# Earlier start of the next head's decay step in the gated delta rule: release conditions on TensorE and GpSimd, and the order of GpSimd's work

A Trainium2 kernel in raw Bass, reviewed for correctness before it was run.

## The reference

~~~python
import jax, jax.numpy as jnp
from jax import lax
import numpy as np
import math
D_MODEL = 1024
BATCH = 1
SEQ = 512
DEPTH = 1
SB_HEADS = 8
SB_HEAD_DIM = 64
SB_WIDTH = SB_HEADS * SB_HEAD_DIM
SB_BLOCK = 128
GDN_HEADS = 4
GDN_HEAD_DIM = 128
GDN_WIDTH = GDN_HEADS * GDN_HEAD_DIM
GDN_CHUNK = 64
CONV_K = 4
EPS = 1e-6
SPLIT_SIZES = (3 * SB_WIDTH, SB_WIDTH, 3 * GDN_WIDTH, GDN_WIDTH, GDN_HEADS, GDN_HEADS, D_MODEL, D_MODEL)
N_IN = 3 * SB_WIDTH + SB_WIDTH + 3 * GDN_WIDTH + GDN_WIDTH + 2 * GDN_HEADS + 2 * D_MODEL
def rms_norm(x, w):
    xf = x.astype(jnp.float32)
    y = xf * lax.rsqrt(jnp.mean(xf * xf, axis=-1, keepdims=True) + EPS)
    return (y * w.astype(jnp.float32)).astype(x.dtype)
def l2_normalize(x):
    return x * lax.rsqrt(jnp.sum(x * x, axis=-1, keepdims=True) + EPS)
def split_heads(t, n_heads, head_dim):
    b, s, _ = t.shape
    return t.reshape(b, s, n_heads, head_dim).transpose(0, 2, 1, 3)
def merge_heads(t):
    b, h, s, d = t.shape
    return t.transpose(0, 2, 1, 3).reshape(b, s, h * d)
def stick_breaking_attention(q, k, v):
    seq = q.shape[2]
    scale = SB_HEAD_DIM ** -0.5
    outs = []
    for blk in range(seq // SB_BLOCK):
        t0 = blk * SB_BLOCK
        t1 = t0 + SB_BLOCK
        qb = q[:, :, t0:t1].astype(jnp.float32)
        kb = k[:, :, :t1].astype(jnp.float32)
        vb = v[:, :, :t1].astype(jnp.float32)
        z = jnp.einsum('bhqd,bhkd->bhqk', qb, kb) * scale
        q_pos = t0 + jnp.arange(SB_BLOCK)[:, None]
        k_pos = jnp.arange(t1)[None, :]
        causal = k_pos < q_pos
        log_keep = jnp.where(causal, -jax.nn.softplus(z), 0.0)
        suffix = lax.cumsum(log_keep, axis=3, reverse=True) - log_keep
        log_a = jax.nn.log_sigmoid(z) + suffix
        a = jnp.where(causal, jnp.exp(log_a), 0.0)
        outs.append(jnp.einsum('bhqk,bhkd->bhqd', a, vb))
    return jnp.concatenate(outs, axis=2).astype(q.dtype)
def causal_depthwise_conv(x, w):
    channels = x.shape[-1]
    return lax.conv_general_dilated(
        x, w[:, None, :].astype(x.dtype), window_strides=(1,), padding=[(CONV_K - 1, 0)],
        dimension_numbers=('NWC', 'WIO', 'NWC'), feature_group_count=channels)
def gated_delta_rule_chunked(q, k, v, g, beta):
    b, h, seq, dk = q.shape
    dv = v.shape[-1]
    c = GDN_CHUNK
    n = seq // c
    q = q * dk ** -0.5
    q = q.reshape(b, h, n, c, dk)
    k = k.reshape(b, h, n, c, dk)
    v = v.reshape(b, h, n, c, dv)
    beta = beta.reshape(b, h, n, c)
    g = jnp.cumsum(g.reshape(b, h, n, c), axis=-1)
    idx = jnp.arange(c)
    lower_incl = idx[:, None] >= idx[None, :]
    strict = idx[:, None] > idx[None, :]
    decay = jnp.exp(jnp.where(lower_incl, g[..., :, None] - g[..., None, :], -jnp.inf))
    kk = jnp.einsum('bhnid,bhnjd->bhnij', k, k)
    m = jnp.where(strict, beta[..., :, None] * kk * decay, 0.0)
    rhs = jnp.concatenate([v * beta[..., None], k * (beta * jnp.exp(g))[..., None]], axis=-1)
    sol = lax.linalg.triangular_solve(m, rhs, left_side=True, lower=True, unit_diagonal=True)
    u = sol[..., :dv]
    w = sol[..., dv:]
    intra = jnp.where(lower_incl, jnp.einsum('bhnid,bhnjd->bhnij', q, k) * decay, 0.0)
    def step(state, inp):
        q_c, k_c, u_c, w_c, g_c, intra_c = inp
        v_new = u_c - jnp.einsum('bhcd,bhde->bhce', w_c, state)
        o = (jnp.einsum('bhcd,bhde->bhce', q_c * jnp.exp(g_c)[..., None], state)
             + jnp.einsum('bhij,bhje->bhie', intra_c, v_new))
        g_last = g_c[..., -1:]
        state = (state * jnp.exp(g_last)[..., None]
                 + jnp.einsum('bhcd,bhce->bhde', k_c * jnp.exp(g_last - g_c)[..., None], v_new))
        return state, o
    chunk_first = lambda t: jnp.moveaxis(t, 2, 0)
    xs = tuple(chunk_first(t) for t in (q, k, u, w, g, intra))
    state0 = jnp.zeros((b, h, dk, dv), jnp.float32)
    _, o = lax.scan(step, state0, xs)
    return jnp.moveaxis(o, 0, 2).reshape(b, h, seq, dv)
def hybrid_layer(x, pre_w, post_w, w_in, conv_w, a_log, dt_bias, gdn_norm_w,
                 w_branch_sb, w_branch_gdn, w_out):
    f32 = jnp.float32
    h = rms_norm(x, pre_w)
    proj = h @ w_in
    points = [int(p) for p in np.cumsum(SPLIT_SIZES)[:-1]]
    sb_qkv, sb_gate, gdn_qkv, gdn_gate, gdn_a, gdn_b, merge_sb, merge_gdn = jnp.split(proj, points, axis=-1)
    q_sb, k_sb, v_sb = [split_heads(t, SB_HEADS, SB_HEAD_DIM) for t in jnp.split(sb_qkv, 3, axis=-1)]
    o_sb = merge_heads(stick_breaking_attention(q_sb, k_sb, v_sb)) * jax.nn.silu(sb_gate)
    gdn_qkv = jax.nn.silu(causal_depthwise_conv(gdn_qkv, conv_w))
    q_g, k_g, v_g = [split_heads(t, GDN_HEADS, GDN_HEAD_DIM).astype(f32) for t in jnp.split(gdn_qkv, 3, axis=-1)]
    q_g = l2_normalize(q_g)
    k_g = l2_normalize(k_g)
    g = (-jnp.exp(a_log.astype(f32)) * jax.nn.softplus(gdn_a.astype(f32) + dt_bias.astype(f32))).transpose(0, 2, 1)
    beta = jax.nn.sigmoid(gdn_b.astype(f32)).transpose(0, 2, 1)
    o_g = gated_delta_rule_chunked(q_g, k_g, v_g, g, beta)
    o_g = merge_heads(rms_norm(o_g, gdn_norm_w)).astype(x.dtype) * jax.nn.silu(gdn_gate)
    merged = (jax.nn.sigmoid(merge_sb) * (o_sb @ w_branch_sb)
              + jax.nn.sigmoid(merge_gdn) * (o_g @ w_branch_gdn))
    y = merged @ w_out
    return x + rms_norm(y, post_w)
def first_inputs(seed: int = 0) -> dict:
    key = jax.random.key(seed)
    ks = jax.random.split(key, 12)
    f32 = jnp.float32
    def normal(k, shape, scale):
        return jax.random.normal(k, shape, f32) * scale
    x = normal(ks[0], (BATCH, SEQ, D_MODEL), 1.0)
    pre_norm_w = 1.0 + normal(ks[1], (DEPTH, D_MODEL), 0.05)
    post_norm_w = 1.0 + normal(ks[2], (DEPTH, D_MODEL), 0.05)
    w_in = normal(ks[3], (DEPTH, D_MODEL, N_IN), D_MODEL ** -0.5)
    conv_w = normal(ks[4], (DEPTH, CONV_K, 3 * GDN_WIDTH), CONV_K ** -0.5)
    a_log = jnp.log(jax.random.uniform(ks[5], (DEPTH, GDN_HEADS), f32, minval=0.5, maxval=16.0))
    dt = jnp.exp(jax.random.uniform(ks[6], (DEPTH, GDN_HEADS), f32,
                                    minval=math_log(0.001), maxval=math_log(0.1)))
    dt_bias = dt + jnp.log(-jnp.expm1(-dt))
    gdn_norm_w = 1.0 + normal(ks[7], (DEPTH, GDN_HEAD_DIM), 0.05)
    w_branch_sb = normal(ks[8], (DEPTH, SB_WIDTH, D_MODEL), SB_WIDTH ** -0.5)
    w_branch_gdn = normal(ks[9], (DEPTH, GDN_WIDTH, D_MODEL), GDN_WIDTH ** -0.5)
    w_out = normal(ks[10], (DEPTH, D_MODEL, D_MODEL), D_MODEL ** -0.5)
    return {"x": x, "pre_norm_w": pre_norm_w, "post_norm_w": post_norm_w, "w_in": w_in,
            "conv_w": conv_w, "a_log": a_log, "dt_bias": dt_bias, "gdn_norm_w": gdn_norm_w,
            "w_branch_sb": w_branch_sb, "w_branch_gdn": w_branch_gdn, "w_out": w_out}
def math_log(v):
    return float(np.log(v))
def first_block(x, pre_norm_w, post_norm_w, w_in, conv_w, a_log, dt_bias, gdn_norm_w,
              w_branch_sb, w_branch_gdn, w_out):
    for layer in range(DEPTH):
        x = hybrid_layer(x, pre_norm_w[layer], post_norm_w[layer], w_in[layer], conv_w[layer],
                         a_log[layer], dt_bias[layer], gdn_norm_w[layer],
                         w_branch_sb[layer], w_branch_gdn[layer], w_out[layer])
    return x
DIFF_HEADS = 4
DIFF_HEAD_DIM = 64
DIFF_WIDTH = DIFF_HEADS * 2 * DIFF_HEAD_DIM
FOX_HEADS = 8
FOX_HEAD_DIM = 64
FOX_WIDTH = FOX_HEADS * FOX_HEAD_DIM
MIX_WIDTH = DIFF_WIDTH + FOX_WIDTH
IN_COLS = 3 * DIFF_WIDTH + 3 * FOX_WIDTH + FOX_HEADS
D_FF = 4 * D_MODEL
N_BUCKETS = 32
MAX_DISTANCE = 128
Q_BLOCK = 128
NEG = -1e30
def rmsnorm(x, g):
    xf = x.astype(jnp.float32)
    y = xf * lax.rsqrt(jnp.mean(xf * xf, axis=-1, keepdims=True) + EPS)
    return (y * g.astype(jnp.float32)).astype(x.dtype)
def t5_bucket(dist):
    max_exact = N_BUCKETS // 2
    d = jnp.maximum(dist, 1).astype(jnp.float32)
    large = max_exact + (jnp.log(d / max_exact) / math.log(MAX_DISTANCE / max_exact)
                         * (N_BUCKETS - max_exact))
    large = jnp.minimum(large.astype(jnp.int32), N_BUCKETS - 1)
    return jnp.where(dist < max_exact, dist, large)
def token_mixer(h, w_in, b_f, lam_q1, lam_k1, lam_q2, lam_k2, subln_g, rel_bias, lambda_init):
    B, S, _ = h.shape
    proj = h @ w_in
    o = 0
    dq = proj[..., o:o + DIFF_WIDTH].reshape(B, S, 2 * DIFF_HEADS, DIFF_HEAD_DIM); o += DIFF_WIDTH
    dk = proj[..., o:o + DIFF_WIDTH].reshape(B, S, 2 * DIFF_HEADS, DIFF_HEAD_DIM); o += DIFF_WIDTH
    dv = proj[..., o:o + DIFF_WIDTH].reshape(B, S, DIFF_HEADS, 2 * DIFF_HEAD_DIM); o += DIFF_WIDTH
    fq = proj[..., o:o + FOX_WIDTH].reshape(B, S, FOX_HEADS, FOX_HEAD_DIM); o += FOX_WIDTH
    fk = proj[..., o:o + FOX_WIDTH].reshape(B, S, FOX_HEADS, FOX_HEAD_DIM); o += FOX_WIDTH
    fv = proj[..., o:o + FOX_WIDTH].reshape(B, S, FOX_HEADS, FOX_HEAD_DIM); o += FOX_WIDTH
    f_logit = proj[..., o:o + FOX_HEADS].astype(jnp.float32) + b_f.astype(jnp.float32)
    cum = jnp.cumsum(jax.nn.log_sigmoid(f_logit), axis=1)
    cum_k = jnp.transpose(cum, (0, 2, 1))
    lam = (jnp.exp(jnp.sum(lam_q1.astype(jnp.float32) * lam_k1.astype(jnp.float32)))
           - jnp.exp(jnp.sum(lam_q2.astype(jnp.float32) * lam_k2.astype(jnp.float32)))
           + lambda_init)
    dist_bias = rel_bias[t5_bucket(jnp.arange(S))]
    kpos = jnp.arange(S)
    nb = S // Q_BLOCK
    def to_blocks(a):
        return jnp.swapaxes(a.reshape(B, nb, Q_BLOCK, *a.shape[2:]), 0, 1)
    def block(args):
        i, qd, qf, cq = args
        qpos = i * Q_BLOCK + jnp.arange(Q_BLOCK)
        rel = qpos[:, None] - kpos[None, :]
        causal = rel >= 0
        sd = jnp.einsum('bqhd,bkhd->bhqk', qd, dk).astype(jnp.float32) * (DIFF_HEAD_DIM ** -0.5)
        bias = jnp.transpose(dist_bias[jnp.maximum(rel, 0)], (2, 0, 1)).astype(jnp.float32)
        sd = sd.reshape(B, DIFF_HEADS, 2, Q_BLOCK, S) + bias[:, None]
        pd = jax.nn.softmax(jnp.where(causal, sd, NEG), axis=-1)
        ad = pd[:, :, 0] - lam * pd[:, :, 1]
        od = jnp.einsum('bhqk,bkhe->bqhe', ad.astype(dv.dtype), dv)
        od = rmsnorm(od, subln_g) * (1.0 - lambda_init)
        sf = jnp.einsum('bqhd,bkhd->bhqk', qf, fk).astype(jnp.float32) * (FOX_HEAD_DIM ** -0.5)
        sf = sf + jnp.transpose(cq, (0, 2, 1))[..., :, None] - cum_k[..., None, :]
        pf = jax.nn.softmax(jnp.where(causal, sf, NEG), axis=-1)
        of = jnp.einsum('bhqk,bkhd->bqhd', pf.astype(fv.dtype), fv)
        return jnp.concatenate([od.reshape(B, Q_BLOCK, DIFF_WIDTH),
                                of.reshape(B, Q_BLOCK, FOX_WIDTH)], axis=-1)
    out = lax.map(block, (jnp.arange(nb), to_blocks(dq), to_blocks(fq), to_blocks(cum)))
    return jnp.swapaxes(out, 0, 1).reshape(B, S, MIX_WIDTH)
def second_inputs(seed: int = 0) -> dict:
    key = jax.random.key(seed)
    ks = jax.random.split(key, 20)
    f32 = jnp.float32
    nrm = lambda k, shape, s: jax.random.normal(k, shape, f32) * s
    return {
        "x": jax.random.normal(ks[0], (BATCH, SEQ, D_MODEL), f32),
        "ln_attn_pre": 1.0 + nrm(ks[1], (DEPTH, D_MODEL), 0.05),
        "w_in": nrm(ks[2], (DEPTH, D_MODEL, IN_COLS), D_MODEL ** -0.5),
        "b_f": 2.0 + nrm(ks[3], (DEPTH, FOX_HEADS), 0.1),
        "lam_q1": nrm(ks[4], (DEPTH, DIFF_HEAD_DIM), 0.1),
        "lam_k1": nrm(ks[5], (DEPTH, DIFF_HEAD_DIM), 0.1),
        "lam_q2": nrm(ks[6], (DEPTH, DIFF_HEAD_DIM), 0.1),
        "lam_k2": nrm(ks[7], (DEPTH, DIFF_HEAD_DIM), 0.1),
        "subln_g": 1.0 + nrm(ks[8], (DEPTH, 2 * DIFF_HEAD_DIM), 0.05),
        "rel_bias": nrm(ks[9], (N_BUCKETS, DIFF_HEADS), 0.5),
        "w_out": nrm(ks[10], (DEPTH, MIX_WIDTH, D_MODEL), MIX_WIDTH ** -0.5),
        "ln_attn_post": 1.0 + nrm(ks[11], (DEPTH, D_MODEL), 0.05),
        "ln_mlp_pre": 1.0 + nrm(ks[12], (DEPTH, D_MODEL), 0.05),
        "w_up": nrm(ks[13], (DEPTH, D_MODEL, D_FF), D_MODEL ** -0.5),
        "w_down": nrm(ks[14], (DEPTH, D_FF, D_MODEL), D_FF ** -0.5),
        "ln_mlp_post": 1.0 + nrm(ks[15], (DEPTH, D_MODEL), 0.05),
    }
def second_block(x, ln_attn_pre, w_in, b_f, lam_q1, lam_k1, lam_q2, lam_k2, subln_g, rel_bias,
              w_out, ln_attn_post, ln_mlp_pre, w_up, w_down, ln_mlp_post):
    for l in range(DEPTH):
        lambda_init = 0.8 - 0.6 * math.exp(-0.3 * l)
        h = rmsnorm(x, ln_attn_pre[l])
        mix = token_mixer(h, w_in[l], b_f[l], lam_q1[l], lam_k1[l], lam_q2[l], lam_k2[l],
                          subln_g[l], rel_bias, lambda_init)
        x = x + rmsnorm(mix @ w_out[l], ln_attn_post[l])
        h = rmsnorm(x, ln_mlp_pre[l])
        u = jnp.square(jax.nn.relu(h @ w_up[l]))
        x = x + rmsnorm(u @ w_down[l], ln_mlp_post[l])
    return x
def setup_inputs(seed=0):
    out = dict(first_inputs(seed))
    for name, value in second_inputs(seed + 1).items():
        if name != "x":
            out[name + "_2"] = value
    return out
def reference(
    x, pre_norm_w, post_norm_w, w_in, conv_w, a_log, dt_bias, gdn_norm_w, w_branch_sb,
    w_branch_gdn, w_out, ln_attn_pre_2, w_in_2, b_f_2, lam_q1_2, lam_k1_2, lam_q2_2, lam_k2_2,
    subln_g_2, rel_bias_2, w_out_2, ln_attn_post_2, ln_mlp_pre_2, w_up_2, w_down_2,
    ln_mlp_post_2,
):
    x = first_block(
        x, pre_norm_w, post_norm_w, w_in, conv_w, a_log, dt_bias, gdn_norm_w, w_branch_sb,
        w_branch_gdn, w_out,
    )
    return second_block(
        x, ln_attn_pre_2, w_in_2, b_f_2, lam_q1_2, lam_k1_2, lam_q2_2, lam_k2_2, subln_g_2,
        rel_bias_2, w_out_2, ln_attn_post_2, ln_mlp_pre_2, w_up_2, w_down_2, ln_mlp_post_2,
    )
_drawn_inputs = setup_inputs
def setup_inputs(seed=0):
    import zlib
    import numpy as np
    out = dict(_drawn_inputs(seed))
    spreads = {}
    factors = {'b_f_2': 39.216, 'lam_q1_2': 26.158, 'lam_k1_2': 2.782, 'lam_q2_2': 8.0, 'lam_k2_2': 8.0}
    for name, (base, spread) in spreads.items():
        noise = np.random.default_rng([zlib.crc32(name.encode()), seed]).standard_normal(out[name].shape)
        drawn = base * np.exp(spread * noise) if base else spread * noise
        out[name] = __import__('jax').numpy.asarray(drawn.astype(out[name].dtype))
    for name, factor in factors.items():
        out[name] = (out[name] * factor).astype(out[name].dtype)
    return out
~~~

## The kernel before

This version passed the check below.

Parts that the change does not touch are left out, as marked.

~~~python
import numpy as np
import concourse.bass as bass
from concourse import mybir
F32 = mybir.dt.float32
F32R = mybir.dt.float32r
BF16 = mybir.dt.bfloat16
ALU = mybir.AluOpType
ACT = mybir.ActivationFunctionType
AXX = mybir.AxisListType.X
P = 128
T, D = 512, 1024
NT, KT = T // P, D // P
KB = 1024
EPS = 1e-6
NEG = -1e30
LAM_INIT = 0.8 - 0.6 * float(np.exp(-0.3 * 0))
MATS = ["ident", "upper", "after", "negtri", "ones", "negones", "causal", "before", "notbefore"]
LEVELS = 7
SLABS_A = 0
SLABS_MERGE = 32
SLABS_BRANCH = 48
SLABS_OUT = 56
SLABS_B = 64
SLABS_OUT2 = 88
SLABS_UP = 96
SLABS_DOWN = 128
SLABS_END = 160
A_COLS = [2048, 2560, 3072, 0, 512, 1024, 1536, 3584]
B_COLS = [0, 512, 1024, 1536, 2048, 2560]
MERGE0 = 4104
OUT2_K = (0, 4, 2, 6)
PARTS = ((0, 0), (0, 1), (1, 0))
# ... lines 33 to 59 left out
class Memory:
    def __init__(self, nc):
# ... lines 62 to 105 left out
        self.banks = [nc.alloc_psum_tensor(f"bank{b}", [P, T], F32).ap() for b in range(8)]
# ... lines 107 to 120 left out
        self.skew = nc.dram_tensor("skew", (4, P * 384 + 128), F32, kind="Internal").ap()
# ... lines 122 to 164 left out
class Signals:
    def __init__(self, nc):
# ... lines 167 to 187 left out
        self.inv, self.lev_c, self.lev_ps, self.lev_y, self.lev_zero = one("inv"), one("lev_c"), one("lev_ps"), one("lev_y"), one("lev_zero")
        self.state_ps, self.state, self.w_set = one("state_ps"), one("state"), one("w_set")
        self.o_sum, self.o_dve, self.o_act, self.ogd_lo = one("o_sum"), one("o_dve"), one("o_act"), one("ogd_lo")
        self.sb_qk, self.sb_T, self.sb_v = one("sb_qk"), one("sb_T"), one("sb_v")
        self.sb_z, self.sb_act, self.sb_l, self.sb_la, self.sb_cs, self.sb_av = (
# ... lines 193 to 199 left out
        self.d_ps, self.d_act, self.d_max, self.d_w, self.d_o = two("d_ps"), two("d_act"), two("d_max"), two("d_w"), two("d_o")
        self.d_rstd, self.d_n, self.d_mT, self.d_mhi, self.d_mix = one("d_rstd"), one("d_n"), one("d_mT"), one("d_mhi"), one("d_mix")
        self.f_qk, self.f_vT, self.f_v = one("f_qk"), one("f_vT"), one("f_v")
        self.f_cps, self.f_c, self.f_ps, self.f_dve, self.f_act = two("f_cps"), two("f_c"), two("f_ps"), two("f_dve"), two("f_act")
        self.f_mT, self.f_mhi, self.f_mix = one("f_mT"), one("f_mhi"), one("f_mix")
        self.relu, self.u_sq, self.u_hi, self.u_lo = two("relu"), one("u_sq"), four("u_hi"), four("u_lo")
        self.out = one("out_stored")
def v4(x):
    return x.rearrange("p (c f) -> p c f", c=4)
def over4(m):
    return m.unsqueeze(1).broadcast_to([P, 4, P])
def along(c4):
    return c4.unsqueeze(2).broadcast_to([P, 4, P])
def chunk(x, c):
    return x[:, c * P:(c + 1) * P]
def by_level(x, l):
    return x.rearrange("p (cb two w) -> p cb two w", two=2, w=1 << l)
def sync_program(nc, t, out, m, s):
    sp = nc.sync
    w1, w2 = t["w_in"], t["w_in_2"]
    for j in range(NT):
        sp.dma_start(m.x1[:, j, :], t["x"][0, j * P:(j + 1) * P, :]).then_inc(s.x_in[j], 16)
    sp.dma_start(m.consts[:, 0, :], t["shape_consts"][:, 0:P]).then_inc(s.rows_in, 16)
    row = 0
    for name, n in (("conv_w", 48), ("pre_norm_w", 8), ("ln_attn_pre_2", 8), ("ln_mlp_pre_2", 8), ("gdn_norm_w", 1)):
        src = t[name]
        flat = src.rearrange("a i (n c) -> (a i n) c", c=P) if len(src.shape) == 3 else src.rearrange("a (n c) -> (a n) c", c=P)
        sp.dma_start(m.stage[row:row + n, :], flat).then_inc(s.rows_in, 16)
        row += n
    def begin(n):
        if n >= 4:
            sp.wait_ge(s.slab_lo[n % 4], n // 4)
    def columns(w, c0, k0):
        return w[0].rearrange("(k p) n -> p k n", p=P)[:, k0:k0 + 4, c0:c0 + P]
    def raw_k8(n):
        return m.raw_ring[:, n % 4, :].rearrange("p (k n) -> p k n", k=8)
    def tall(n, low, high, c0, high_k0):
        begin(n)
        sp.dma_start(raw_k8(n)[:, 0:4, :], columns(low, c0, 0)).then_inc(s.filled[n % 4], 16)
        sp.dma_start(raw_k8(n)[:, 4:8, :], columns(high, c0, high_k0)).then_inc(s.filled[n % 4], 16)
    def wide(n, w, k0, c0):
        begin(n)
        rows = w[0].rearrange("(k p) n -> p k n", p=P)
        slot = m.raw_ring[:, n % 4, :].rearrange("p (k n) -> p k n", k=2)
        for j in range(2):
            sp.dma_start(slot[:, j, :], rows[:, k0 + j, c0:c0 + 512]).then_inc(s.filled[n % 4], 16)
    for n in range(32):
        i, c = divmod(n, 8)
        tall(SLABS_A + n, w1, w1, A_COLS[c] + i * P, 4)
        if n == 1:
            sp.dma_start(m.wab.rearrange("p (k n) -> p k n", k=8),
                         w1[0].rearrange("(k p) n -> p k n", p=P)[:, :, 4096:4104]).then_inc(s.wab_in, 16)
            sp.dma_start(m.consts[:, 1:17, :].rearrange("p a b -> p (a b)"), t["shape_consts"][:, P:]).then_inc(s.mats_in, 16)
            sp.dma_start(m.dtb, t["dt_bias"][0].partition_broadcast(P)).then_inc(s.small_in, 16)
            sp.dma_start(m.alog, t["a_log"][0].partition_broadcast(P)).then_inc(s.small_in, 16)
            sp.dma_start(m.bfb, t["b_f_2"][0].partition_broadcast(P)).then_inc(s.small_in, 16)
            sp.dma_start(m.hot, t["bias_consts"][:, 0:384]).then_inc(s.small_in, 16)
            sp.dma_start(m.rel, t["rel_bias_2"]).then_inc(s.small_in, 16)
            for v, name in zip(m.lam_v, ("lam_q1_2", "lam_k1_2", "lam_q2_2", "lam_k2_2")):
                sp.dma_start(v, t[name][0].partition_broadcast(P)).then_inc(s.small_in, 16)
    for n in range(16):
        tall(SLABS_MERGE + n, w1, w1, MERGE0 + n * P, 4)
    for n in range(8):
        tall(SLABS_BRANCH + n, t["w_branch_sb"], t["w_branch_gdn"], n * P, 0)
    for n in range(8):
        half, kk = divmod(n, 4)
        wide(SLABS_OUT + n, t["w_out"], 2 * kk, half * 512)
    for n in range(24):
        i, c = divmod(n, 6)
        tall(SLABS_B + n, w2, w2, B_COLS[c] + i * P, 4)
    for n in range(8):
        half, kk = divmod(n, 4)
        wide(SLABS_OUT2 + n, t["w_out_2"], 2 * kk if half else OUT2_K[kk], half * 512)
    for n in range(32):
        tall(SLABS_UP + n, t["w_up_2"], t["w_up_2"], n * P, 4)
    for n in range(32):
        half, kk = divmod(n, 16)
        wide(SLABS_DOWN + n, t["w_down_2"], 2 * kk, half * 512)
    for j in range(NT):
        for half in range(2):
            f = slice(512 * half, 512 * half + 512)
            sp.wait_ge(s.rows, 5 * (8 + j) + half + 4)
            sp.dma_start(out[0, j * P:(j + 1) * P, f], m.x1[:, j, f]).then_inc(s.out, 16)
    sp.wait_ge(s.out, 16 * 2 * NT)
def tensor_program(nc, m, s):
    pe = nc.tensor
    banks, mat = m.banks, m.mat
    ident = mat["ident"]
    def warm(bank, us):
        for _ in range(int(us * 2400 / (4 * T))):
            pe.matmul(bank, ident, over4(ident), start=True, stop=True)
    class Tall:
        def __init__(self, slab, tiles, bank_free, k_ready=None):
            self.slab, self.tiles, self.bank_free, self.k_ready, self.at = slab, tiles, bank_free, k_ready, 0
        def to(self, end):
            while self.at < end:
                tile, term = divmod(self.at, 24)
                k, part = divmod(term, 3)
                n, bank = self.slab + tile, banks[tile % 2]
                if term == 0:
                    pe.wait_ge(s.slab_lo[n % 4], n // 4 + 1)
                    self.bank_free(tile)
                if tile == 0 and part == 0 and self.k_ready is not None:
                    pe.wait_ge(s.hT_lo, self.k_ready + k + 1)
                a, b = PARTS[part]
                p = pe.matmul(bank, m.slab_k8(n % 4)[:, a, k, :], m.hT[:, b, k, :], start=term == 0, stop=term == 23)
                if term == 23:
                    p.then_inc(s.slab_done[n % 4], 1)
                self.at += 1
        def rest(self):
            self.to(24 * self.tiles)
    def norm_transposes(scr, r):
        norm_banks = (2, 3, 4, 5, 6, 7, 1)
        pe.wait_ge(s.n_scaled, 4 * (r + 1))
        for k in range(KT):
            b = norm_banks[k % 7]
            if k == 7:
                pe.wait_ge(s.hT_lo, 8 * r + 1)
            for j in range(NT):
                p = pe.transpose(chunk(banks[b], j), scr[:, j, k * P:(k + 1) * P], ident)
            p.then_inc(s.n_T, 1)
    def narrow(w, acc):
        for k in range(KT):
            for part, (a, b) in enumerate(PARTS):
                p = pe.matmul(acc[0:8, :], w[:, a, k, :], m.hT[:, b, k, :], start=k == 0 and part == 0, stop=k == KT - 1 and part == 2)
        return p
    def narrow_rows(sums, acc):
        for j in range(NT):
            p = pe.transpose(acc[:, j * 8:(j + 1) * 8], sums[:, j * P:(j + 1) * P], ident[0:8, 0:8])
        return p
    pe.wait_ge(s.rows_in, 16 * 6)
    pe.transpose(banks[2][:, 0:73], m.stage[0:73, :], ident[0:73, 0:73]).then_inc(s.cols_T, 1)
    warm(banks[3], 5.2)
    pe.wait_ge(s.cols, 1)
    norm_transposes(m.scr, 0)
    def tile_a_free(first):
        def wait(tile):
            if (first + tile) // 2:
                pe.wait_ge(s.tile_a[tile % 2], (first + tile) // 2)
        return wait
    tiles = Tall(SLABS_A, 8, tile_a_free(0), 0)
    tiles.to(85)
    pe.wait_ge(s.small_dve, 1)
    narrow(m.wab_s.rearrange("p two (k n) -> p two k n", k=8), banks[5]).then_inc(s.small_pe, 1)
    tiles.to(93)
    pe.wait_ge(s.small_dve, 10)
    narrow_rows(m.ab_sums, banks[6]).then_inc(s.small_pe, 1)
    tiles.to(98)
    pe.wait_ge(s.small_dve, 9)
    pe.wait_ge(s.hT_lo, 8)
    for h in range(4):
        p = pe.matmul(banks[2 + h][:, 0:384], m.relb[:, h, :], m.hot, start=True, stop=True)
        if h == 3:
            p.then_inc(s.small_pe, 1)
    pe.wait_ge(s.small_dve, 18)
    gb = banks[7].rearrange("p (a n) -> p a n", a=8)
    for n, name in enumerate(("upper", "after", "ones")):
        p = pe.matmul(gb[:, n, 0:16].rearrange("p (h c) -> p h c", h=4), mat[name], m.gates[:, :, 0, :], start=True, stop=True)
    p.then_inc(s.small_pe, 1)
    tiles.rest()
    qT, kT, bv, bk, kd, qg, intra, MT, Ca, Cb, X, XT, PP, misc, tmp, gate = m.gbuf
    S = misc[:, 0:P]
    Cs, CX = (Ca, Cb), (PP, tmp)
    def delta_decay(i):
        if i:
            pe.wait_ge(s.ogd_lo, i)
        else:
            pe.wait_ge(s.small_act, 11)
            pe.wait_ge(s.small_act, 14)
        pe.wait_ge(s.decay_in, 5 * i + 1)
        pe.matmul(banks[5], mat["after"], Ca, start=True, stop=True)
        pe.matmul(banks[7], mat["ones"], Ca, start=True, stop=True).then_inc(s.delta_ps, 1)
    def delta_decay_rows(i):
        pe.wait_ge(s.decay_in, 5 * i + 2)
        pe.matmul(banks[6], mat["upper"], Cb, start=True, stop=True).then_inc(s.delta_ps, 1)
    def delta_q_sum(i):
        pe.wait_ge(s.qk_sq, 2 * i + 1)
        pe.wait_ge(s.decay_exp, 3 * i + 1)
        pe.matmul(banks[5], mat["ones"], tmp, start=True, stop=True).then_inc(s.delta_ps, 1)
    def delta_k_sum(i):
        pe.wait_ge(s.qk_sq, 2 * i + 2)
        pe.wait_ge(s.decay_exp, 3 * i + 2)
        pe.matmul(banks[6], mat["ones"], XT, start=True, stop=True).then_inc(s.delta_ps, 1)
    def delta_v_rows(i):
        pe.wait_ge(s.v_dve, 2 * i + 2)
        pe.wait_ge(s.decay_exp, 3 * i + 3)
        for c in range(4):
            p = pe.transpose(chunk(banks[7], c), chunk(PP, c), ident)
        p.then_inc(s.delta_ps, 1)
    def delta_gram(i):
        pe.wait_ge(s.qk_norm, 3 * i + 2)
        for c in range(4):
            p = pe.matmul(chunk(banks[5], c), chunk(kT, c), chunk(kT, c), start=True, stop=True)
        p.then_inc(s.delta_ps, 1)
        for c in range(4):
            p = pe.matmul(chunk(banks[6], c), chunk(kT, c), chunk(qT, c), start=True, stop=True)
        p.then_inc(s.delta_ps, 1)
        pe.wait_ge(s.qk_norm, 3 * i + 3)
        for c in range(4):
            p = pe.transpose(chunk(banks[7], c), chunk(kT, c), ident)
        p.then_inc(s.delta_ps, 1)
        pe.wait_ge(s.gram_set, 2 * i + 1)
        for c in range(4):
            p = pe.transpose(chunk(banks[5], c), chunk(X, c), ident)
        p.then_inc(s.delta_ps, 1)
    def delta_level_first(i, l):
        C, w = Cs[l % 2], 1 << l
        pe.wait_ge(s.lev_c, 6 * i + l)
        if l == 1:
            pe.wait_ge(s.inv, 15 * i + 4)
        else:
            pe.wait_ge(s.inv, 15 * i + 2 * l + 2)
        for c in range(4):
            o = banks[5][:, c * 64:(c + 1) * 64].rearrange("p (b w) -> p b w", w=w)
            p = pe.matmul(o, chunk(C, c), by_level(chunk(X, c), l)[:, :, 0, :], start=True, stop=True)
        p.then_inc(s.lev_ps, 1)
    def delta_level_second(i, l):
        Y, w = CX[l % 2], 1 << l
        pe.wait_ge(s.lev_y, 6 * i + l)
        pe.wait_ge(s.lev_zero, 6 * i + l)
        if l == 1:
            pe.wait_ge(s.bk_kd, 2 * (i + 1))
            pe.wait_ge(s.gram_set, 2 * i + 2)
        for c in range(4):
            o = banks[6][:, c * 64:(c + 1) * 64].rearrange("p (b w) -> p b w", w=w)
            p = pe.matmul(o, chunk(Y, c), by_level(chunk(XT, c), l)[:, :, 1, :], start=True, stop=True)
        if l < LEVELS - 1:
            for c in range(4):
                o = banks[7][:, c * 64:(c + 1) * 64].rearrange("p (b w) -> p b w", w=w)
                p = pe.matmul(o, chunk(XT, c), by_level(chunk(Y, c), l)[:, :, 0, :], start=True, stop=True)
        p.then_inc(s.lev_ps, 1)
    def delta_solve(i):
        pe.wait_ge(s.inv, 15 * (i + 1))
        for c in range(4):
            p = pe.matmul(chunk(banks[5], c), chunk(XT, c), chunk(bv, c), start=True, stop=True)
        p.then_inc(s.state_ps, 1)
        for c in range(4):
            p = pe.matmul(chunk(banks[7], c), chunk(bk, c), chunk(XT, c), start=True, stop=True)
        p.then_inc(s.state_ps, 1)
    def delta_from_state(i, c):
        pe.wait_ge(s.state, 7 * i + 2 * c)
        pe.wait_ge(s.w_set, i + 1)
        pe.matmul(banks[5][:, 0:P], chunk(Cb, c), S, start=True, stop=True).then_inc(s.state_ps, 1)
        pe.wait_ge(s.qg, i + 1)
        pe.matmul(chunk(banks[7], c), S, chunk(qg, c), start=True, stop=False)
    def delta_chunk(i, c):
        pe.wait_ge(s.state, 7 * i + 2 * c + 1)
        pe.wait_ge(s.w_set, i + 1)
        p = pe.matmul(chunk(banks[7], c), chunk(Ca, c), chunk(intra, c), start=c == 0, stop=True)
        if c < 3:
            pe.matmul(banks[6][:, 0:P], chunk(kd, c), chunk(Ca, c), start=True, stop=True).then_inc(s.state_ps, 1)
        else:
            p.then_inc(s.state_ps, 1)
    def delta_o_sum(i):
        pe.wait_ge(s.o_act, 4 * i + 1)
        pe.matmul(banks[5], mat["ones"], tmp, start=True, stop=True).then_inc(s.o_sum, 1)
    qc, kc, vn, La, Lb, pa, pb, Csa, Csb, sgate = m.sbuf
    def stick_v_rows(i):
        if i:
            pe.wait_ge(s.osb_dve, 2 * i)
        else:
            pe.wait_ge(s.small_act, 11)
        pe.wait_ge(s.tile_a[1], 4 * i + 3)
        for c in range(4):
            p = pe.transpose(chunk(banks[4], c), m.rawsb[:, 2, c * P:(c + 1) * P], ident)
        p.then_inc(s.sb_T, 1)
    def stick_z(i, h, j):
        bank, hp, w = banks[2 + h], slice(64 * h, 64 * h + 64), T - P * j
        if j == 3:
            pe.wait_ge(s.sb_qk, 2 * i + 2)
            pe.wait_ge(s.sb_v, i + 1)
        else:
            pe.wait_ge(s.sb_act[h], 16 * i + 4 * (3 - j))
        pe.matmul(bank[:, 0:w], kc[hp, j * P:(j + 1) * P], qc[hp, j * P:T], start=True, stop=True).then_inc(s.sb_z[h], 1)
    def stick_log(i, h, j):
        bank, w = banks[2 + h], T - P * j
        L, C = (La, Lb)[h], (Csa, Csb)[h]
        pe.wait_ge(s.sb_l[h], 8 * i + 2 * (4 - j))
        if j < 3:
            pe.wait_ge(s.sb_cs[h], 5 * i + 2 * (3 - j) - 1)
        pe.matmul(bank[:, 0:P], m.ident_b, m.notbefore_b, start=False, stop=True, skip_group_check=True)
        p = pe.matmul(bank[:, 0:w], mat["negtri"], L[:, 0:w], start=False, stop=True, skip_group_check=True)
        if j < 3:
            p = pe.matmul(bank[:, P:w], mat["negones"], C[:, (j + 1) * P:T], start=False, stop=True, skip_group_check=True)
        p.then_inc(s.sb_la[h], 1)
    def stick_av(i, h, j):
        hp, w = slice(64 * h, 64 * h + 64), T - P * j
        a = (pa, pb)[h]
        pe.wait_ge(s.sb_act[h], 16 * i + 4 * (4 - j))
        pe.matmul(banks[4][hp, j * P:T], vn[:, j * P + 64 * h:j * P + 64 * h + 64], a[:, 0:w],
                  start=j == 3, stop=True, skip_group_check=True).then_inc(s.sb_av[h], 1)
    for i in range(3):
        tiles = Tall(SLABS_A + 8 * (i + 1), 8, tile_a_free(8 * (i + 1)))
        tiles.to(6)
        delta_decay(i)
        tiles.to(16)
        delta_decay_rows(i)
        tiles.to(41)
        delta_q_sum(i)
        stick_v_rows(i)
        tiles.to(65)
        stick_z(i, 0, 3)
        stick_z(i, 1, 3)
        delta_k_sum(i)
        delta_v_rows(i)
        tiles.to(78)
        stick_log(i, 0, 3)
        stick_log(i, 1, 3)
        tiles.to(80)
        delta_gram(i)
        stick_z(i, 0, 2)
        stick_av(i, 0, 3)
        stick_z(i, 1, 2)
        stick_av(i, 1, 3)
        tiles.to(98)
        delta_level_first(i, 1)
        stick_log(i, 0, 2)
        stick_log(i, 1, 2)
        delta_level_second(i, 1)
        stick_z(i, 0, 1)
        stick_av(i, 0, 2)
        stick_z(i, 1, 1)
        stick_av(i, 1, 2)
        delta_level_first(i, 2)
        tiles.to(105)
        delta_level_second(i, 2)
        tiles.to(110)
        delta_level_first(i, 3)
        stick_log(i, 0, 1)
        stick_log(i, 1, 1)
        delta_level_second(i, 3)
# ... lines 531 to 651 left out
    pe.wait_ge(s.osb_dve, 8)
    pe.wait_ge(s.ogd_lo, 4)
    for c in range(8):
        n = SLABS_BRANCH + c
# ... lines 656 to 724 left out
    DIFF_T = ((3, 0), (2, 1))
# ... lines 726 to 1005 left out
def scalar_program(nc, t, m, s):
# ... lines 1007 to 1092 left out
    CX = (PP, tmp)
# ... lines 1094 to 1129 left out
    def delta_w(i):
        act.wait_ge(s.state_ps, 9 * i + 2)
        act.copy(Cb, banks[7]).then_inc(s.w_set, 1)
    def delta_out(i):
        act.wait_ge(s.o_dve, 3 * i + 1)
        act.activation(tmp, X, ACT.Square).then_inc(s.o_act, 1)
        act.wait_ge(s.o_sum, i + 1)
        act.activation(tmp, banks[5], ACT.Ln, bias=m.eps_c, scale=1.0 / P).then_inc(s.o_act, 1)
        act.wait_ge(s.o_act, 4 * i + 2)
        act.activation(tmp, tmp, ACT.Exp, scale=-0.5).then_inc(s.o_act, 1)
    def delta_out_high(i):
        act.wait_ge(s.o_dve, 3 * i + 3)
        act.copy(m.ogd[:, 0, i, :], X).then_inc(s.o_act, 1)
    qc, kc, vn, La, Lb, pa, pb, Csa, Csb, sgate = m.sbuf
    def stick_v(i):
# ... lines 1145 to 1348 left out
    DIFF_T = ((3, 0), (2, 1))
# ... lines 1350 to 1510 left out
def vector_program(nc, t, m, s):
# ... lines 1512 to 1568 left out
    S = misc[:, 0:P]
    CX = (PP, tmp)
    def delta_begin(i):
        if i:
            dve.wait_ge(s.ogd_lo, i)
        else:
            dve.wait_ge(s.skew_out, 64)
# ... lines 1576 to 1625 left out
    def delta_u(i):
        dve.wait_ge(s.state_ps, 9 * i + 1)
        dve.tensor_copy(Ca, banks[5]).then_inc(s.state, 1)
    def delta_state(i, c):
        dve.wait_ge(s.state_ps, 9 * i + 2 * c + 3)
        if c == 0:
            dve.wait_ge(s.qg, i + 1)
            dve.tensor_copy(S, banks[6][:, 0:P]).then_inc(s.state, 1)
        else:
            dve.scalar_tensor_tensor(S, S, m.gates[:, i, 4, c:c + 1], banks[6][:, 0:P], ALU.mult, ALU.add).then_inc(s.state, 1)
        dve.wait_ge(s.state_ps, 9 * i + 2 * c + 4)
        dve.tensor_tensor(chunk(Ca, c + 1), chunk(Ca, c + 1), banks[5][:, 0:P], ALU.subtract).then_inc(s.state, 1)
    def delta_out(i):
        dve.wait_ge(s.state_ps, 9 * i + 9)
        dve.tensor_copy(X, banks[7]).then_inc(s.o_dve, 1)
        dve.wait_ge(s.o_act, 4 * i + 3)
        dve.scalar_tensor_tensor(X, X, m.gnw_col, tmp, ALU.mult, ALU.mult).then_inc(s.o_dve, 1)
        dve.wait_ge(s.o_dve, 3 * i + 2)
        dve.tensor_tensor(X, X, gate, ALU.mult).then_inc(s.o_dve, 1)
    def delta_out_low(i):
        dve.wait_ge(s.o_act, 4 * i + 4)
        dve.tensor_tensor(m.ogd[:, 1, i, :], X, m.ogd[:, 0, i, :].bitcast(F32), ALU.subtract).then_inc(s.ogd_lo, 1)
    qc, kc, vn, La, Lb, pa, pb, Csa, Csb, sgate = m.sbuf
    def stick_qk(i):
# ... lines 1650 to 1833 left out
    DIFF_T = ((3, 0), (2, 1))
# ... lines 1835 to 1888 left out
        dve.wait_ge(s.f_ps[h], 12 * i + 3 * t_ + 1)
        if t_ == 0:
            dve.wait_ge(s.f_c[h], i + 1)
        else:
            dve.wait_ge(s.f_ps[h], 12 * i + 3 * t_)
        dve.tensor_tensor_reduce(out=fox_rows[2 * h][:, 0:w], in0=banks[6 + h][:, 0:w], in1=fox_rows[2 * h + 1][:, 0:w], scale=1.0,
                                 scalar=-3.0e38, op0=ALU.add, op1=ALU.max, accum_out=mx).then_inc(s.f_dve[h], 1)
        dve.wait_ge(s.f_dve[h], at + 1)
        dve.tensor_scalar(mx, mx, -1.0, None, ALU.mult).then_inc(s.f_dve[h], 1)
    def fox_recip(i, h, t_):
        st = stat[:, 16 + 4 * h:20 + 4 * h]
        dve.wait_ge(s.f_act[h], 8 * i + 2 * t_ + 1)
        dve.reciprocal(st[:, 2:3], st[:, 1:2]).then_inc(s.f_dve[h], 1)
    def fox_o(i, h, t_):
        st = stat[:, 16 + 4 * h:20 + 4 * h]
        dve.wait_ge(s.f_ps[h], 12 * i + 3 * t_ + 3)
        dve.wait_ge(s.f_dve[h], 16 * i + 4 * t_ + 3)
        dve.tensor_scalar(of_[:, t_ * P + 64 * h:t_ * P + 64 * h + 64], banks[6 + h][:, 0:64], st[:, 2:3], None, ALU.mult).then_inc(s.f_dve[h], 1)
    def fox_mix(i):
        dve.wait_ge(s.f_mhi, i + 1)
        dve.tensor_tensor(m.mix[:, 1, 4 + i, :], banks[7], m.mix[:, 0, 4 + i, :].bitcast(F32), ALU.subtract).then_inc(s.f_mix, 1)
    for i in range(3):
        heads_qk(i)
        diff_max(i, 0, 0, 0, 2)
        diff_max(i, 0, 0, 1, 3)
        diff_max(i, 1, 0, 0, 4)
        diff_max(i, 1, 0, 1, 5)
        diff_weights(i, 0, 0)
        fox_max(i, 0, 0)
        diff_weights(i, 1, 0)
        fox_max(i, 1, 0)
        fox_recip(i, 0, 0)
        fox_recip(i, 1, 0)
        fox_o(i, 0, 0)
        fox_o(i, 1, 0)
        fox_max(i, 0, 1)
        fox_max(i, 1, 1)
        fox_recip(i, 0, 1)
        fox_recip(i, 1, 1)
        diff_o(i, 0, 0, 3)
        diff_o(i, 1, 0, 5)
        fox_o(i, 0, 1)
        fox_o(i, 1, 1)
        diff_max(i, 0, 1, 0, 2)
        diff_max(i, 0, 1, 1, 3)
        diff_weights(i, 0, 1)
        diff_max(i, 1, 1, 0, 4)
        diff_max(i, 1, 1, 1, 5)
        diff_weights(i, 1, 1)
        fox_max(i, 0, 2)
        fox_max(i, 1, 2)
        fox_recip(i, 0, 2)
        fox_recip(i, 1, 2)
        diff_o(i, 0, 1, 3)
        fox_o(i, 0, 2)
        fox_o(i, 1, 2)
        diff_o(i, 1, 1, 5)
        fox_max(i, 0, 3)
        fox_max(i, 1, 3)
        fox_recip(i, 0, 3)
        fox_recip(i, 1, 3)
        diff_norm(i)
        diff_mix(i, 4)
        fox_o(i, 0, 3)
        fox_o(i, 1, 3)
        fox_mix(i)
    i = 3
    heads_qk(i)
    diff_max(i, 0, 0, 0, 4)
    diff_max(i, 1, 0, 0, 5)
    fox_max(i, 0, 0)
    fox_recip(i, 0, 0)
    fox_max(i, 1, 0)
    fox_recip(i, 1, 0)
    diff_max(i, 0, 0, 1, 4)
    diff_weights(i, 0, 0)
    diff_max(i, 1, 0, 1, 5)
    diff_weights(i, 1, 0)
    fox_o(i, 0, 0)
    fox_o(i, 1, 0)
    fox_max(i, 0, 1)
    fox_recip(i, 0, 1)
    fox_max(i, 1, 1)
    fox_recip(i, 1, 1)
    fox_o(i, 0, 1)
    diff_o(i, 1, 0, 5)
    diff_o(i, 0, 0, 4)
    fox_o(i, 1, 1)
    diff_max(i, 1, 1, 0, 5)
    fox_max(i, 0, 2)
    fox_recip(i, 0, 2)
    diff_max(i, 0, 1, 0, 4)
    fox_max(i, 1, 2)
    fox_recip(i, 1, 2)
    diff_max(i, 1, 1, 1, 5)
    diff_weights(i, 1, 1)
    diff_max(i, 0, 1, 1, 4)
    diff_weights(i, 0, 1)
    fox_o(i, 0, 2)
    fox_o(i, 1, 2)
    fox_max(i, 0, 3)
    fox_recip(i, 0, 3)
    fox_max(i, 1, 3)
    fox_recip(i, 1, 3)
    diff_o(i, 0, 1, 4)
    diff_o(i, 1, 1, 5)
    fox_o(i, 0, 3)
    fox_o(i, 1, 3)
    diff_norm(i)
    diff_mix(i, 5)
    fox_mix(i)
    dve.wait_ge(s.post_in, 32)
    residual(1, (0, 1, 2, 3), (4, 5, 6, 7), m.post2, m.junk2, m.scr3)
    norm_low(2, m.mprew_col)
    def split_u_low(c):
        q = c % 4
        k0 = 2 * (c % 16)
        dve.wait_ge(s.u_hi[q], c // 4 + 1)
        dve.tensor_tensor(m.ring_u[:, q, 1, :], m.u[:, k0:k0 + 2, :].rearrange("p a b -> p (a b)"),
                          m.ring_u[:, q, 0, :].bitcast(F32), ALU.subtract).then_inc(s.u_lo[q], 1)
    for c in range(32):
        dve.wait_ge(s.relu[c % 2], c // 2 + 1)
        dve.tensor_tensor(m.u[:, c, :], m.u[:, c, :], m.u[:, c, :], ALU.mult).then_inc(s.u_sq, 1)
        if c == 3:
            split_u_low(0)
    for c in range(1, 32):
        split_u_low(c)
    dve.wait_ge(s.post_in, 48)
    for j in range(NT):
        row_add(2, j, 4 + j, j, m.post3, m.junk3)
def gpsimd_program(nc, m, s):
    pool = nc.gpsimd
    mat, stat = m.mat, m.stat
    def split(n):
        q = n % 4
        pool.wait_ge(s.slab_hi[q], n // 4 + 1)
        pool.tensor_tensor(m.ring[:, q, 1, :], m.raw_ring[:, q, :], m.ring[:, q, 0, :].bitcast(F32), ALU.subtract).then_inc(s.slab_lo[q], 1)
    def rstd(dst, n, ready, value, done, before):
        w = dst.shape[1]
        pool.wait_ge(ready, value)
        pool.tensor_scalar(dst, dst, 1.0 / n, EPS, ALU.mult, ALU.add).then_inc(done, 1)
        pool.wait_ge(done, 2 * before + 1)
        pool.tensor_tensor(dst, dst, m.half_c[:, 0:1].broadcast_to([P, w]) if w > 1 else m.half_c[:, 0:1], ALU.pow).then_inc(done, 1)
    def norm_rstd(r, j, col):
        rstd(stat[:, col + j:col + j + 1], D, s.n_sq, 4 * r + j + 1, s.n_rstd, 4 * r + j)
    def row_rstd(r, j):
        rstd(stat[:, 10 + 3 * j:11 + 3 * j], D, s.rows, 5 * (4 * r + j) + 1, s.r_rstd, 4 * r + j)
    def diff_rstd(i):
        pool.wait_ge(s.d_act[0], 8 * (i + 1))
        rstd(stat[:, 24:28], P, s.d_act[1], 8 * (i + 1), s.d_rstd, i)
    def residual(r):
        for j in range(NT):
            row_rstd(r, j)
            if j:
                norm_rstd(r + 1, j - 1, 4)
        norm_rstd(r + 1, NT - 1, 4)
    pool.wait_ge(s.memsets, 3)
    for j in range(NT):
        norm_rstd(0, j, 0)
    for n in range(10):
        split(n)
    MT, Ca, Cb = m.gbuf[7:10]
    Cs = (Ca, Cb)
    def delta_gates(i):
        if i:
            pool.wait_ge(s.ogd_lo, i)
        else:
            pool.wait_ge(s.small_dve, 20)
            pool.wait_ge(s.skew_out, 64)
        pool.tensor_tensor(v4(Ca), over4(mat["upper"]), along(m.gates[:, i, 0, :]), ALU.mult).then_inc(s.decay_in, 1)
        pool.tensor_tensor(v4(Cb), over4(mat["after"]), along(m.gates[:, i, 0, :]), ALU.mult).then_inc(s.decay_in, 1)
    def delta_masks(i):
        pool.wait_ge(s.decay_exp, 3 * i + 1)
        pool.tensor_tensor(v4(Ca), v4(Ca), over4(mat["upper"]), ALU.mult).then_inc(s.decay_in, 1)
        pool.wait_ge(s.decay_exp, 3 * i + 2)
        pool.tensor_tensor(v4(Cb), v4(Cb), over4(mat["after"]), ALU.mult).then_inc(s.decay_in, 1)
        pool.wait_ge(s.decay_in, 5 * i + 4)
        pool.tensor_tensor(v4(Cb), v4(Cb), along(m.gates[:, i, 1, :]), ALU.mult).then_inc(s.decay_in, 1)
    def delta_level(i, l):
        if l == 1:
            pool.wait_ge(s.mT_set, i + 1)
            pool.wait_ge(s.gram_set, 2 * i + 2)
            pool.wait_ge(s.gram_set, 2 * i + 1)
        elif l > 2:
            pool.wait_ge(s.lev_ps, 12 * i + 2 * l - 5)
        pool.tensor_tensor(v4(Cs[l % 2]), v4(MT), over4(m.levelT[l]), ALU.mult).then_inc(s.lev_c, 1)
    Ls, Csums = m.sbuf[3:5], m.sbuf[7:9]
    def stick_sums(i, h, j):
        q0, w = P * j, T - P * j
        pool.wait_ge(s.sb_la[h], 4 * i + 4 - j)
        if j < 3:
            pool.tensor_tensor(Csums[h][:, q0 + P:T], Csums[h][:, q0 + P:T], Ls[h][:, P:w], ALU.add).then_inc(s.sb_cs[h], 1)
        pool.tensor_tensor(Csums[h][:, q0:q0 + P], Ls[h][:, 0:P], mat["ones"], ALU.mult).then_inc(s.sb_cs[h], 1)
    for i in range(3):
        n = SLABS_A + 8 * (i + 1) + 2
        delta_gates(i)
        split(n)
        delta_masks(i)
        split(n + 1)
        split(n + 2)
        stick_sums(i, 0, 3)
        stick_sums(i, 1, 3)
        delta_level(i, 1)
        delta_level(i, 2)
        split(n + 3)
        delta_level(i, 3)
        stick_sums(i, 0, 2)
        stick_sums(i, 1, 2)
        delta_level(i, 4)
        delta_level(i, 5)
        stick_sums(i, 0, 1)
        stick_sums(i, 1, 1)
        delta_level(i, 6)
        for q in range(4, 8):
            split(n + q)
    i = 3
    n = SLABS_MERGE + 2
    delta_gates(i)
    split(n)
    delta_masks(i)
    split(n + 1)
    split(n + 2)
    delta_level(i, 1)
    delta_level(i, 2)
    split(n + 3)
    delta_level(i, 3)
    stick_sums(i, 0, 3)
    stick_sums(i, 1, 3)
    delta_level(i, 4)
    stick_sums(i, 0, 2)
    stick_sums(i, 1, 2)
    delta_level(i, 5)
    stick_sums(i, 0, 1)
    stick_sums(i, 1, 1)
    delta_level(i, 6)
    for n in range(SLABS_MERGE + 6, SLABS_OUT + 8):
        split(n)
    residual(0)
    for n in range(SLABS_B, SLABS_B + 8):
        split(n)
    for i in range(3):
        n = SLABS_B + 6 * i + 8
        for q in range(4):
            split(n + q)
        diff_rstd(i)
        split(n + 4)
        split(n + 5)
    for n in range(SLABS_OUT2 + 2, SLABS_OUT2 + 6):
        split(n)
    diff_rstd(3)
    split(SLABS_OUT2 + 6)
    split(SLABS_OUT2 + 7)
    residual(1)
    for n in range(SLABS_UP, SLABS_END):
        split(n)
    for j in range(NT):
        row_rstd(2, j)
def program(nc, t, out, per):
    m, s = Memory(nc), Signals(nc)
    sync_program(nc, t, out, m, s)
    tensor_program(nc, m, s)
    scalar_program(nc, t, m, s)
    vector_program(nc, t, m, s)
    gpsimd_program(nc, m, s)
    return {}
_INS = ["x", "pre_norm_w", "post_norm_w", "w_in", "conv_w", "a_log", "dt_bias", "gdn_norm_w", "w_branch_sb",
        "w_branch_gdn", "w_out", "ln_attn_pre_2", "w_in_2", "b_f_2", "lam_q1_2", "lam_k1_2", "lam_q2_2",
        "lam_k2_2", "subln_g_2", "rel_bias_2", "w_out_2", "ln_attn_post_2", "ln_mlp_pre_2", "w_up_2",
        "w_down_2", "ln_mlp_post_2"]
def declared(nc, shapes, per):
    t = {n: nc.dram_tensor(f"in_{n}", s, F32, kind="ExternalInput").ap() for n, s in shapes.items()}
    out = nc.dram_tensor("out_0", shapes["x"], F32, kind="ExternalOutput").ap()
    return program(nc, t, out, per)
def kernel(**inputs):
    import concourse.bacc as _bacc
    from concourse.bass_utils import run_bass_kernel_spmd as _run
    arrays = {n: np.ascontiguousarray(inputs[n]) for n in _INS}
    arrays["shape_consts"] = shape_constants()
    arrays["bias_consts"] = bias_constants()
    shapes = {n: a.shape for n, a in arrays.items()}
    per = declared(_bacc.Bacc("TRN2", target_bir_lowering=False, num_devices=1), shapes, {})
    nc = _bacc.Bacc("TRN2", target_bir_lowering=False, num_devices=1)
    declared(nc, shapes, per)
    r = _run(nc, [{f"in_{n}": a for n, a in arrays.items()}], core_ids=[0])
    return r.results[0]["out_0"]
~~~

## The change

The change starts head `i`'s decay computation before head `i-1`'s output has been fully normalised, gated and split. GpSimd builds the gate operands `Ca` and `Cb` as soon as TensorE has finished the previous head's last state matmul, with `delta_gates(i + 1)` placed between two weight-slab splits of the preceding trip. TensorE starts the decay matmuls once banks 5 and 7 have been read out, instead of waiting for the previous head's low half in `ogd`.

~~~diff
--- before.py
+++ after.py
@@ -361,9 +361,10 @@
     S = misc[:, 0:P]
     Cs, CX = (Ca, Cb), (PP, tmp)
     def delta_decay(i):
         if i:
-            pe.wait_ge(s.ogd_lo, i)
+            pe.wait_ge(s.o_act, 4 * (i - 1) + 2)
+            pe.wait_ge(s.o_dve, 3 * (i - 1) + 1)
         else:
             pe.wait_ge(s.small_act, 11)
             pe.wait_ge(s.small_act, 14)
         pe.wait_ge(s.decay_in, 5 * i + 1)
@@ -2050,9 +2051,9 @@
     MT, Ca, Cb = m.gbuf[7:10]
     Cs = (Ca, Cb)
     def delta_gates(i):
         if i:
-            pool.wait_ge(s.ogd_lo, i)
+            pool.wait_ge(s.state_ps, 9 * i)
         else:
             pool.wait_ge(s.small_dve, 20)
             pool.wait_ge(s.skew_out, 64)
         pool.tensor_tensor(v4(Ca), over4(mat["upper"]), along(m.gates[:, i, 0, :]), ALU.mult).then_inc(s.decay_in, 1)
@@ -2078,11 +2079,11 @@
         pool.wait_ge(s.sb_la[h], 4 * i + 4 - j)
         if j < 3:
             pool.tensor_tensor(Csums[h][:, q0 + P:T], Csums[h][:, q0 + P:T], Ls[h][:, P:w], ALU.add).then_inc(s.sb_cs[h], 1)
         pool.tensor_tensor(Csums[h][:, q0:q0 + P], Ls[h][:, 0:P], mat["ones"], ALU.mult).then_inc(s.sb_cs[h], 1)
+    delta_gates(0)
     for i in range(3):
         n = SLABS_A + 8 * (i + 1) + 2
-        delta_gates(i)
         split(n)
         delta_masks(i)
         split(n + 1)
         split(n + 2)
@@ -2098,13 +2099,15 @@
         delta_level(i, 5)
         stick_sums(i, 0, 1)
         stick_sums(i, 1, 1)
         delta_level(i, 6)
-        for q in range(4, 8):
-            split(n + q)
+        split(n + 4)
+        split(n + 5)
+        delta_gates(i + 1)
+        split(n + 6)
+        split(n + 7)
     i = 3
     n = SLABS_MERGE + 2
-    delta_gates(i)
     split(n)
     delta_masks(i)
     split(n + 1)
     split(n + 2)
~~~

## The check

The check is the build for the chip, then a run in the instruction-level simulator with its race detector on. The run must end, and the outputs must be finite and agree with the reference within bounds. The ways it can end:

A. it passes
B. a data race: two accesses to the same memory (SBUF, PSUM or DRAM) that nothing orders, a PSUM bank conflict among them
C. a semaphore race: a wait that different increments can meet, or an increment or clear that is not ordered with a wait and can change what the wait sees
D. deadlock or hang: instructions wait on each other for ever, whether the build finds the cycle, the simulator stops, or the run times out
E. NaN or inf turns up in an output or on the way
F. wrong values: finite, but they differ from the reference by more than the check allows
G. a read of memory that was never written or still holds another tile's data, or an access out of bounds
H. the build refuses the kernel: no space, an operand or instruction that the hardware rules do not allow, or a check of the builder such as low-precision accumulation
I. the chip stops the program with an error

## The review, before the run

**Ca and Cb (GpSimd now writes earlier).** The new wait is `pool.wait_ge(s.state_ps, 9 * i)`.
- One head increments `state_ps` two times in `delta_solve`, three times in `delta_from_state` (its waits and DVE's `9 * i + 2 * c + 4` fit c = 1..3) and four times in `delta_chunk`. That makes 9.
- The ninth increment sits on the c = 3 matmul that reads `chunk(Ca, 3)`. The last read of `Cb`, in `delta_from_state(3)`, is the eighth. All increments come from TensorE in order.
- DVE's last write to `Ca` is the seventh `state` increment, and `delta_chunk(3)` waits for `7 * i + 7`.
- ACT's write of `Cb` is covered by `w_set`. GpSimd's own level writes are covered by TensorE's `lev_c` waits.
- Of the buffers in `gbuf`, `delta_out` touches only `X`, `tmp` and `gate`. Both buffers are free.

**Banks 5 and 7 (TensorE now writes earlier).**
- Bank 5 is last read by the `Ln`, the second of four `o_act` increments. The wait `4 * (i - 1) + 2` is exactly that one.
- Bank 7 is last read by `tensor_copy(X, banks[7])`, the first of three `o_dve` increments. The wait `3 * (i - 1) + 1` matches.
- Bank 6 is last read by DVE's c = 2 state update, already ordered by `state` before `delta_from_state(3)`.
- Each of these semaphores has one incrementing engine, so no wait can be met by the wrong increment.

**Ordering that came indirectly from `ogd_lo`.** This deserves the least trust, because ACT's decay code is not shown.
- In the old version the decay waited for `ogd_lo`, which needs `delta_out_high(i-1)` on ACT. Every ACT instruction that depends on decay `i` must therefore already follow `delta_out_high(i-1)` in ACT's stream, or the old kernel would have hung.
- `delta_out_high` waits for `o_dve` at `3 * i + 3`, so DVE's reads of `tmp` and `gate` are over by then.
- Only `delta_out_low`'s read of `X` and `ogd` is left open. A race would need a decay exponential written into `X`.
- `delta_masks` shows that the first two land in `Ca` and `Cb`. The third, exp of the cumulative gate for `qg`, appears to land in `misc`: `delta_state(i, 0)` waits for `qg` before it overwrites `S = misc[:, 0:P]`.
- `misc` is free by then, since the last reads of `S` precede the ninth `state_ps`.
- DVE keeps its own `dve.wait_ge(s.ogd_lo, i)` in `delta_begin`, so buffers it refills are still protected.

**Deadlock.**
- In trip `i`, `n = 8(i+1)+2`. TensorE's trip uses slabs `8(i+1)` to `8(i+1)+7`, and the last is `n + 5`, split before `delta_gates(i + 1)`.
- The delayed splits `n + 6` and `n + 7` are slabs 0 and 1 of the next trip. TensorE needs them only after `delta_chunk(i, 3)`.
- Raw slab `n + 10` waits for split `n + 6`. Its ring slot also needs TensorE to finish slab `n + 6`, so ACT cannot need it earlier.
- All `stick_sums` and `delta_level` of trip `i` precede the new wait. No cycle is found.

**Trips and counts.** `delta_gates` runs for 0 before the loop and for 1, 2, 3 inside it; the later call is removed. Each head still adds 2 + 3 to `decay_in`, matching `5 * i + 1` to `5 * i + 4`. The slab order stays contiguous through 32 and 33 and then `SLABS_MERGE + 2` = 34.

**Initialisation, build and numerics.** `m.gates` for all heads is ready after `small_dve` reaches 20, which `delta_gates(0)` waits for. No operand, shape or dtype changes, and the arithmetic is the same.

Chances: A 88%, B 7%, C 1%, D 2%, E 0.5%, F 1%, G 0.3%, H 0.1%, I 0.1%.

Forecast: A

## The result

The version passed the check. It also gave the right result on a Trainium2 chip.

## Which parts matter

Each of these was run through the same check:

- the change without its part at lines 365 to 365 (from `pe.wait_ge(s.ogd_lo, i)`) of the kernel before: passed the check
- the change without its part at lines 2054 to 2054 (from `pool.wait_ge(s.ogd_lo, i)`) of the kernel before: passed the check
- the change without its part at lines 2082 to 2084 (from `for i in range(3):`) of the kernel before: failed with a data race ("RaceCondition: Single-core race (core 0) / WRITE(g8_101) without proper synchronization with prior op WRITE(g8_101) which is Pool instruction #51, but this WRITE is only synchronized with Pool instructions through #49. / Prior Instruction I-10608 :  PL TensorTensor wait:S[state_ps]>=9 out=[dt.float32@g8_101_set:[[512, 128], [1, 512]]] in=[dt.float32@consts_54_set+128:[[2176, 128], [0, 4], [1, 128]], dt.float32@gates_64_set+20:[[80, 128], [1, 4], [0, 128]]] op=AluOpType.mult  update:S[decay_in]++1")

## Why

The change holds because each moved access still follows the last use of what it overwrites, and each new wait names that last use.

**Ca and Cb.** GpSimd now refills them after `pool.wait_ge(s.state_ps, 9 * i)`. One head adds nine to `state_ps`:
- two in `delta_solve`;
- one for each of the three products DVE subtracts, from `delta_from_state`;
- four in `delta_chunk`.

The ninth belongs to the c = 3 matmul reading `chunk(Ca, c)`, the last reader of `Ca`. That matmul waits for `7 * i + 2 * c + 1`, which is `7 * i + 7`, DVE's last update of `Ca`. The last reader of `Cb` is the eighth increment. `delta_out` touches neither buffer. A wait of `9 * i - 1` would have let GpSimd overwrite `Ca` under that matmul (not run).

**GpSimd against itself.** `delta_level(i, 6)` is GpSimd's last write of `Ca`, since `Cs[6 % 2]` is `Ca`. The first-stage level matmul waits for `s.lev_c` at `6 * i + l`, so the ninth `state_ps` also proves that write finished.

The failing run shows what happens without such a chain. With only the part at the loop head put back, `delta_gates(i)` at the top of a trip repeats the `delta_gates(i + 1)` that ended the previous one.
- The report's `gates_64_set+20` is head 1, because a head takes 5 × 4 = 20 columns.
- `S[state_ps]>=9` is head 1's wait, and `g8` matches `Ca`, entry 8 of `gbuf`.
- The repeated call finds that wait already met, so nothing orders it after the first call's write. Program order on GpSimd did not satisfy the detector.
- The repeat would also add two extra counts to `decay_in` and let every later `5 * i + k` threshold be met too early. The run stopped before that could show.

**Banks 5 and 7.** `delta_decay` writes both. Bank 5's last reader is the `Ln` in `delta_out`, the second of four `o_act` increments, and the wait is `4 * (i - 1) + 2`. Bank 7's last reader is `dve.tensor_copy(X, banks[7])`, the first of three `o_dve` increments, and the wait is `3 * (i - 1) + 1`. By the printed lines, waiting for one `o_act` less would not itself have covered the `Ln` (not run). The `o_dve` wait is already implied by the `o_act` wait: the `Ln` waits for `o_sum`, the matmul of `delta_o_sum` waits for the `Square`, and the `Square` waits for that first `o_dve`.

**Deadlock.** `delta_gates(i + 1)` comes after `split(n + 5)`, the last slab of TensorE's current trip, and after all of that trip's `delta_level` and `stick_sums` calls. The two delayed splits feed the next trip. The run with GpSimd's wait returned to `ogd_lo` at the new position also passed, so even a later release closes no cycle there.

**Which parts are independent.** Restoring `ogd_lo` on TensorE alone, or on GpSimd alone, passes. Either relaxation therefore passes the check without the other. The hoist of `delta_gates(0)` and the call at the end of the trip must go together.

**Not settled.** The ACT lines that write the decay exponentials are not printed, so which buffers they fill is inferred. The clean run shows that no unordered access was reported there. Weaker waits, and another position for `delta_gates(i + 1)`, were not run.

## On a chip

This version gave the right result on a Trainium2 chip, so for it the simulator pass was borne out. The PSUM page of the Trainium skill says that colliding accesses to one bank and quadrant raise an error and spoil data, so the order that the new bank waits keep matters there too. Whether the variant reported as a race would go wrong on a chip was not run.

## The review in hindsight

The forecast of A was right. The deciding step was counting the nine `state_ps` increments and matching the ninth to the last read of `Ca`, together with pinning bank 5 to the second `o_act` and bank 7 to the first `o_dve`.

The line "GpSimd's own level writes are covered by TensorE's `lev_c` waits" addressed the kind of hazard the failing variant later showed, a GpSimd write over an earlier GpSimd write. The check that `delta_gates` runs once for each head was the other half of it.

The argument that the old kernel would have hung if dependent ACT work came before `delta_out_high(i-1)` is sound for an in-order engine. It replaced lines that could not be read. The claim that the third exponential lands in `misc` remains an inference.

## What to carry to other kernels

When a wait is relaxed from the end of a stage to the last use of a buffer, list every bank and buffer the early instruction overwrites and match each to the exact increment made by the last access to it on each engine, directly or through a chain of waits. Ask also which later instructions on other engines got their order from the old wait. When a call is moved across a loop boundary, check that the prologue call, the call in the loop and the removed calls together run it once for each trip. A repeated call can find its wait already met and race with its own earlier write on the same engine, as the failing run showed.
